# A change to a kernel

A Trainium2 kernel in Tile. Each change is traced through the code before it is run; then its result is given, and at the end why.

## The inputs

From the reference program:

~~~python
D_MODEL = 1024
BATCH = 1
SEQ = 512
DEPTH = 2
DEC_BATCH = 8
DEC_SEQ = 8
PAST_LEN = 4096
PAGE_SIZE = 128
N_MIXERS = 4
ALPHA = (2 * DEPTH) ** 0.25
BETA = (8 * DEPTH) ** -0.25
LN_EPS = 1e-5
RMS_EPS = 1e-5
S5_WIDTH = D_MODEL
S5_GROUP = 16
S5_GROUPS = S5_WIDTH // S5_GROUP
S5_STATE = 64
POOL_WIDTH = D_MODEL
POOL_WINDOWS = (2, 4, 8, 16)
POOL_GROUP = POOL_WIDTH // len(POOL_WINDOWS)
POOL_BUF = max(POOL_WINDOWS) - 1
CMLP_WIDTH = D_MODEL
CMLP_CHUNK = 128
CMLP_HEADS = 4
CMLP_HEAD_DIM = CMLP_WIDTH // CMLP_HEADS
SSD_INNER = 2 * D_MODEL
SSD_HEAD_DIM = 64
SSD_HEADS = SSD_INNER // SSD_HEAD_DIM
SSD_STATE = 128
SSD_GROUPS = 4
SSD_CONV = 4
SSD_CHUNK = 128
SSD_CONV_DIM = SSD_INNER + 2 * SSD_GROUPS * SSD_STATE
SSD_PROJ = SSD_INNER + SSD_CONV_DIM + SSD_HEADS
PEER_HEADS = 8
PEER_NKEYS = 128
PEER_EXPERTS = PEER_NKEYS * PEER_NKEYS
PEER_TOPK = 16
PEER_QDIM = 256
PEER_HALF = PEER_QDIM // 2
PEER_BLOCK = 128
kernel_name = 'hybrid_s5_pool_gmlp_ssd_peer_step'
~~~

The reference program's inputs, by name, type and shape:

~~~text
x_prompt: float32 [1, 512, 1024]
x_sample: float32 [8, 8, 1024]
state_s5_re: float32 [8, 64, 64]
state_s5_im: float32 [8, 64, 64]
state_pool: float32 [8, 15, 1024]
state_ssd_conv: float32 [8, 3, 3072]
state_ssd: float32 [8, 32, 64, 128]
s5_w_in: float32 [1024, 1024]
s5_a_re: float32 [64, 64]
s5_a_im: float32 [64, 64]
s5_log_dt: float32 [64]
s5_b_re: float32 [64, 64, 16]
s5_b_im: float32 [64, 64, 16]
s5_c_re: float32 [64, 16, 64]
s5_c_im: float32 [64, 16, 64]
s5_d: float32 [1024]
s5_w_glu: float32 [1024, 1024]
s5_b_glu: float32 [1024]
s5_w_out: float32 [1024, 1024]
pool_w_in: float32 [1024, 1024]
pool_w_grp: float32 [4, 256, 256]
pool_scale: float32 [1024]
pool_w_out: float32 [1024, 1024]
cmlp_w_in: float32 [1024, 2048]
cmlp_b_in: float32 [2048]
cmlp_ln_g: float32 [1024]
cmlp_ln_b: float32 [1024]
cmlp_w_s: float32 [4, 128, 128]
cmlp_b_s: float32 [4, 128]
cmlp_w_out: float32 [1024, 1024]
ssd_w_in: float32 [1024, 5152]
ssd_conv_w: float32 [4, 3072]
ssd_conv_b: float32 [3072]
ssd_dt_bias: float32 [32]
ssd_a_log: float32 [32]
ssd_d: float32 [32]
ssd_norm_g: float32 [2048]
ssd_w_out: float32 [2048, 1024]
ln1_g: float32 [2, 1024]
ln1_b: float32 [2, 1024]
ln2_g: float32 [2, 1024]
ln2_b: float32 [2, 1024]
peer_w_q: float32 [2, 1024, 2048]
peer_keys: float32 [2, 8, 2, 128, 128]
peer_u: float32 [2, 16384, 1024]
peer_v: float32 [2, 16384, 1024]
~~~

## The kernel

This version passes the check below. Parts that the changes do not touch are left out, as marked.

~~~python
from contextlib import ExitStack
import numpy as np
import concourse.bass as bass
import concourse.tile as tile
from concourse import mybir
F32 = mybir.dt.float32
F32R = mybir.dt.float32r
F16 = mybir.dt.float16
I32 = mybir.dt.int32
U32 = mybir.dt.uint32
AF = mybir.ActivationFunctionType
OP = mybir.AluOpType
X = mybir.AxisListType.X
PSUM = bass.MemoryType.PSUM
DRAM = bass.MemoryType.DRAM
D = 1024
KD = 8
SEQ = 512
NB = 8
TS = 64
NT = SEQ + TS
# ... lines 22 to 27 stand in the diff
GS = 16384.0
STEP = -1.0
NG = 12
CR0, CR, GC, PRE = -10.0, (4.5, 6.8), (2.0, 2.0), 1
NPO = 36
XB, WS, WG = 5, (3, 2), 3
# ... lines 34 to 43 stand in the diff
    def __init__(self, k, pool, srcs):
        self.k, self.pool, self.srcs = k, pool, srcs
        self.raw, self.hl = {}, {}
        self.nl = self.nh = self.ns = self.nu = 0
    def load(self, n):
        while self.nl < min(n, len(self.srcs)):
            src, nk = self.srcs[self.nl][:2]
            t = self.pool.tile([128, KD, 128], F32, name="wr", bufs=3)
            self.k.nc.sync.dma_start(t[:, :nk], src)
            self.raw[self.nl] = t[:, :nk]
            self.nl += 1
    def high(self, n):
        while self.nh < min(n, len(self.srcs)):
            self.load(self.nh + 1)
            nk = self.srcs[self.nh][1]
            h = self.pool.tile([128, KD, 128], F32R, name="wh", bufs=2)
            self.k.nc.scalar.activation(h[:, :nk], self.raw[self.nh], AF.Copy)
            self.hl[self.nh] = [h]
            self.nh += 1
    def split(self, n):
        self.high(n)
        while self.ns < min(n, len(self.srcs)):
            nk = self.srcs[self.ns][1]
            h, l = self.hl[self.ns][0], self.pool.tile([128, KD, 128], F32R, name="wl", bufs=2)
            e = self.k.nc.gpsimd if self.srcs[self.ns][2:] else self.k.nc.vector
            e.tensor_tensor(l[:, :nk], self.raw.pop(self.ns), h[:, :nk].bitcast(F32), op=OP.subtract)
            self.hl[self.ns].append(l)
            self.ns += 1
    def next(self, ahead=1):
# ... lines 73 to 89 left out
        return ws
    def ahead(self, low=True):
        self.high(self.nu + 1)
# ... lines 93 to 105 stand in the diff
        self.st, self.pre = {}, []
    def mm(self, out, lhsT, rhs, start, stop):
        self.nc.tensor.matmul(out, lhsT, rhs, start=start, stop=stop)
    def split(self, h, l, src):
        self.nc.scalar.activation(h, src, AF.Copy)
        self.nc.vector.tensor_tensor(l, src, h.bitcast(F32), op=OP.subtract)
    def pool(self, st, name, **kw):
        kw = dict(bufs=1, side="right", reuse_waits="tile") | kw
        return st.enter_context(self.tc.tile_pool(name=name, **kw))
    def ps(self):
        return self.psa.tile([128, 512], F32, name="pa")
    def psB(self):
        return self.psb.tile([128, 512], F32, name="pb")
    def run(self):
        with ExitStack() as ctx:
# ... lines 121 to 123 left out
            P = lambda name, bufs=1, **kw: ctx.enter_context(tc.tile_pool(name=name, bufs=bufs, **kw))
# ... lines 125 to 140 left out
    def consts(self):
        nc, c = self.nc, self.const
        V, G = nc.vector, nc.gpsimd
        it = c.tile([128, 128], I32, name="it")
        G.iota(it, pattern=[[1, 128]], base=0, channel_multiplier=-1)
        self.ident = c.tile([128, 128], F32, name="ident")
        V.tensor_scalar(self.ident, it, 0.0, None, op0=OP.is_equal)
# ... lines 148 to 150 left out
    def route_consts(self, c):
        nc = self.nc
        V, G = nc.vector, nc.gpsimd
        it2 = c.tile([128, 16], I32, name="it2")
        G.iota(it2, pattern=[[1, 16]], base=0, channel_multiplier=0)
# ... lines 156 to 162 left out
        nc, I, O = self.nc, self.I, self.O
# ... lines 164 to 178 left out
    def proj(self, outs, w, xh, xl, nk=KD, k0=0, ks=None):
        h, l = w
        for k in ks or range(nk):
            for i, (a, b) in enumerate(((h, xh), (h, xl), (l, xh))):
                for o, sl in outs:
                    self.mm(o, a[:, k, :], b[:, k0 + k, sl], k == 0 and i == 0, k == nk - 1 and i == 2)
    def exp_(self, out, x, p, tag):
        V = self.nc.vector
        n = x.shape[1]
        m, r, q = (p.tile([128, n], F32, name=f"{tag}{i}") for i in range(3))
        ti = p.tile([128, n], I32, name=f"{tag}i")
        yield V.tensor_scalar(r, x, 88.0, -87.0, op0=OP.min, op1=OP.max)
        yield V.tensor_scalar(m, r, 1.4426950408889634, MAGIC, op0=OP.mult, op1=OP.add)
        yield V.tensor_scalar(m, m, MAGIC, None, op0=OP.subtract)
        yield V.scalar_tensor_tensor(r, m, -0.693359375, r, op0=OP.mult, op1=OP.add)
        V.tensor_scalar(ti, m, 127.0, None, op0=OP.add)
        yield V.scalar_tensor_tensor(r, m, 2.12194440e-4, r, op0=OP.mult, op1=OP.add)
        V.tensor_scalar(ti, ti, 23, None, op0=OP.logical_shift_left)
# ... lines 197 to 199 left out
        yield V.scalar_tensor_tensor(out, q, 1.0, ti.bitcast(F32), op0=OP.add, op1=OP.mult)
    def sincos(self, sn, cs, ang, p):
        V = self.nc.vector
        n = ang.shape[1]
        m, r, z, s, c = (p.tile([128, n], F32, name=f"sc{i}") for i in range(5))
        yield V.tensor_scalar(m, ang, 0.15915494309189535, MAGIC, op0=OP.mult, op1=OP.add)
        yield V.tensor_scalar(m, m, MAGIC, None, op0=OP.subtract)
# ... lines 207 to 209 left out
        yield V.tensor_scalar(r, r, 0.5, None, op0=OP.mult)
        yield V.tensor_tensor(z, r, r, op=OP.mult)
# ... lines 212 to 219 left out
        V.scalar_tensor_tensor(s, s, 1.0, r, op0=OP.add, op1=OP.mult)
        yield V.scalar_tensor_tensor(c, c, -0.5, z, op0=OP.add, op1=OP.mult)
        V.scalar_tensor_tensor(cs, s, -2.0, s, op0=OP.mult, op1=OP.mult)
        yield V.tensor_scalar(c, c, 1.0, None, op0=OP.add)
        V.tensor_scalar(cs, cs, 1.0, None, op0=OP.add)
        yield V.scalar_tensor_tensor(sn, s, 2.0, c, op0=OP.mult, op1=OP.mult)
    def s5(self):
        tc, nc, I, O = self.tc, self.nc, self.I, self.O
        V, G, A, S = nc.vector, nc.gpsimd, nc.scalar, nc.sync
# ... lines 229 to 231 left out
        pc = LC.enter_context(tc.tile_pool(name="s5c", bufs=1, reuse_waits="tile"))
        pt = self.pool(RT, "s5e")
        p2 = self.pool(R2, "s5p")
# ... lines 235 to 240 left out
        def xload(k):
            xraw.append(p2.tile([128, NT], F32, name=f"xraw{k}"))
# ... lines 243 to 259 left out
        BT = LB.enter_context(tc.tile_pool(name="s5t", bufs=1, reuse_waits="tile")).tile([128, 64, 128], F32, name="BT")
# ... lines 261 to 289 left out
        def params():
            dt, mag, ang, sn, cs, lad = (small(k) for k in ("dt", "mag", "ang", "sn", "cs", "lad"))
            den, t1, t2 = (small(k) for k in ("den", "t1", "t2"))
# ... lines 293 to 398 left out
        p2 = self.pool(RH, "s5d")
# ... lines 400 to 421 left out
        def inputs(gps):
            for gp in gps:
# ... lines 424 to 429 left out
                ov = o[:, :4 * NC].rearrange("p (g r c) -> p c r g", g=2, r=2)
# ... lines 431 to 454 left out
        Tb.append(lt.tile([128, 16, 128], F32, name="T2"))
# ... lines 456 to 464 left out
        def steps(jobs):
# ... lines 466 to 498 left out
        gp_ = L0.enter_context(tc.tile_pool(name="s5g", bufs=1, reuse_waits="tile"))
# ... lines 500 to 507 left out
        def yload(m, p, n=2):
            yT[m] = p.tile([128, NT], F32, name="yT", bufs=n)
            S.dma_start(yT[m], dy[128 * m:128 * m + 128].rearrange("d t c -> d (t c)"))
# ... lines 511 to 513 left out
        for g0 in range(0, 64, 8):
            o = [self.ps(), self.ps()]
# ... lines 516 to 525 left out
            if g0 % 16 == 8:
                gs = slice(g0 - 8, g0 + 8)
# ... lines 528 to 531 left out
                for t in range(8):
                    (S if t % 2 else G).dma_start(dyv[t][:, gs, :], U8[16 * t:16 * t + 16, gs, :])
        for st in (R4, RH, RT, R1, R0):
# ... lines 535 to 543 stand in the diff
        gH = p5.tile([128, KD, NT], F32R, name="gH"); gL = p5.tile([128, KD, NT], F32R, name="gL")
        for m in range(KD):
# ... lines 546 to 551 left out
            if m == 1:
                self.W.split(self.W.nu + 2)
        self.route_consts(per)
        def states():
            hf = HF.rearrange("p a r g -> p (a r) g")
            for a0, n in ((0, 2), (2, 4), (6, 4), (10, 4), (14, 4)):
# ... lines 558 to 560 left out
                hT = p5.tile([32, 4, 128], F32, name="hT", bufs=2)
                A.activation(hT[:, :n, :].rearrange("p a b -> p (a b)"), o[:32, :128 * n], AF.Copy)
                for a in range(n):
                    nm = "s5_re" if a % 2 == 0 else "s5_im"
                    dst = O[nm + "_p"][0] if a0 == 0 else O[nm + "_s"][(a0 + a - 2) // 2]
                    G.dma_start(dst.rearrange("(g r) p -> g (r p)", r=2), hT[:, a, :])
# ... lines 567 to 579 left out
        for m in range(KD):
            outs = lambda o: [(o[q][:, :288], slice(288 * q, 288 * q + 288)) for q in range(2)]
            if m < 2:
                if m == 0:
                    first = [(self.W.next(), [self.ps(), self.ps()]) for _ in range(2)]
                    for ks in (range(2), range(2, 4), range(4, 6)):
                        for w, o in first:
                            self.proj(outs(o), w, gH, gL, ks=ks)
                w, o = first[m]
                self.proj(outs(o), w, gH, gL, ks=range(6, KD))
            else:
                w, o = self.W.next(), [self.ps(), self.ps()]
                self.proj(outs(o), w, gH, gL)
            self.W.ahead()
# ... lines 594 to 596 left out
            if m == 1:
                self.x_load(I["x0"])
# ... lines 599 to 606 left out
        L0.close()
        self.out_proj(0)
# ... lines 609 to 617 stand in the diff
        self.nc.sync.dma_start(self.x012, src[:, :3])
        self.nc.sync.dma_start(self.x34, src[:, 3:])
# ... lines 620 to 622 left out
    def out_load(self, wsrc, layer, p):
        def part(i):
            t = p.tile([128, 512], F32, name="wor", bufs=6)
# ... lines 626 to 628 left out
        ln = self.ln_load("ln1", layer, *(p.tile([128, D], F32, name=n) for n in ("gain", "bias")))
        self.wo = part, parts, ln, {}, p
    def out_split(self, n, p):
        part, parts, ln, hl, _ = self.wo
        while len(hl) < min(n, 16):
# ... lines 634 to 638 left out
            if len(parts) < 16:
                parts.append(part(len(parts)))
    def out_proj(self, layer):
        nc, I = self.nc, self.I
# ... lines 643 to 645 left out
        part, parts, ln, hl, _ = self.wo
        def res(tt):
            for half in range(2):
# ... lines 649 to 656 left out
                xs = self.X(tt)[:, 512 * half:512 * half + 512]
# ... lines 658 to 664 left out
        nc, I = self.nc, self.I
# ... lines 666 to 672 left out
    def layer_norm(self, tt, ln, p, name="rs"):
        V = self.nc.vector
        x = self.X(tt)
        v = p.tile([128, 5], F32, name=name, bufs=2)
# ... lines 677 to 681 left out
        yield V.tensor_scalar(yi, ve.bitcast(I32), 1, None, op0=OP.arith_shift_right)
        yield V.tensor_scalar(yi, yi, -1, 0x1ef759df, op0=OP.mult, op1=OP.add)
        for _ in range(3):
            yield V.scalar_tensor_tensor(t, y, ve, y, op0=OP.mult, op1=OP.mult)
            yield V.scalar_tensor_tensor(y, t, 1.5, y, op0=OP.add, op1=OP.mult)
        yield V.scalar_tensor_tensor(x, x, y, ln[1], op0=OP.mult, op1=OP.add)
    def early(self, a, b, ps=None):
        w, o = self.W.next(), (ps or self.ps)()
        self.proj([(o[:, :b - a], slice(a, b))], w, self.xH, self.xL)
        self.pre.append((w, o, a, b))
        if len(self.pre) == 1:
            self.W.ahead()
    def projected(self):
        if self.pre:
            w, o, a, b = self.pre.pop(0)
            c, d = (b, NT) if a == 0 else (0, a)
            outs = [(self.ps()[:, :d - c], slice(c, d))]
# ... lines 699 to 705 stand in the diff
        V = self.nc.vector
        mv = p.tile([128, 3, 2], F32, name="mv")
        v, y, t = (p.tile([128, 3], F32, name=n) for n in ("v4", "y4", "t4"))
        yi = y.bitcast(I32)
        def chain(s):
# ... lines 711 to 714 left out
            for _ in range(3):
# ... lines 716 to 721 left out
        def done(tt):
# ... lines 723 to 725 left out
            if transposed:
                tr[tt] = self.transpose_x(tt, True)
# ... lines 728 to 734 stand in the diff
        for tt in range(2):
            prod(tt)
            if transposed:
                for _ in tr[3 + tt]:
# ... lines 739 to 741 left out
            for _ in res(tt):
# ... lines 743 to 745 left out
        if transposed:
            self.early(ND, NT, self.psB)
            self.early(ND, NT, self.psB)
        two, one, last = chain(slice(0, 2)), chain(slice(2, 3)), res(2)
        next(two)
        for tt in range(2):
            centre(tt)
            next(two)
        for _ in last:
            next(two, None)
        V.bn_aggr(mv[:, 2], self.st.pop(2))
        for _ in two:
# ... lines 758 to 765 left out
        for _ in one:
# ... lines 767 to 779 left out
        for _ in res(0):
            pass
        for tt in range(5):
# ... lines 783 to 797 left out
        for _ in prev:
            pass
    def transpose_x(self, tt, wide=False):
        cols = slice(128 * tt, 128 * tt + 128)
        q = []
        for k0 in (0, 4):
# ... lines 804 to 808 left out
        for k0, o in zip((0, 4), q):
            h = self.xH[:, k0:k0 + 4, cols]
            yield self.nc.vector.tensor_tensor(self.xL[:, k0:k0 + 4, cols], o.rearrange("p (k t) -> p k t", k=4), h.bitcast(F32), op=OP.subtract)
    def pool_mixer(self):
        tc, nc, I, O = self.tc, self.nc, self.I, self.O
        V, G, A, S = nc.vector, nc.gpsimd, nc.scalar, nc.sync
# ... lines 815 to 820 left out
        cp = p.tile([128, KD, 16 + SEQ], F32, name="cp")
        cs = p.tile([128, KD, NB, 24], F32, name="cs")
        sp = p.tile([128, KD, NB, 15], F32, name="sp")
        ci = p.tile([128, 16], I32, name="ci")
        G.iota(ci, pattern=[[1, 16]], base=1, channel_multiplier=0)
# ... lines 826 to 836 left out
        pH = p.tile([128, KD, NT], F32R, name="pH"); pL = p.tile([128, KD, NT], F32R, name="pL")
        def windows(g, m0, nm):
            ms, out = slice(m0, m0 + nm), []
            for buf, n, dst0 in ((cp, SEQ, 0), (cs, 8, SEQ)):
                sh = [128, 2, 16 + SEQ] if buf is cp else [128, 2, NB, 24]
                src, cut = buf[:, ms], lambda t, a, b: t[:, :, a:b] if buf is cp else t[:, :, :, a:b]
                cur = src
                for j in range(g + 1):
                    d = 1 << j
                    lo = 16 - ((2 << g) - (2 << j))
                    nx = p.tile(sh, F32, name=f"win{dst0}", bufs=2)[:, :nm]
                    V.tensor_tensor(cut(nx, lo, 16 + n), cut(cur, lo, 16 + n), cut(cur, lo - d, 16 + n - d), op=OP.add)
                    cur = nx
                po = p.tile([128, 2, n] if buf is cp else [128, 2, NB, n], F32, name=f"po{dst0}", bufs=2)[:, :nm]
                V.scalar_tensor_tensor(po, cut(cur, 16, 16 + n), 1.0 / (2 << g), cut(src, 16, 16 + n), op0=OP.mult, op1=OP.subtract)
                if buf is cp:
                    t = p.tile([128, 2, 16], F32, name="po16", bufs=2)[:, :nm]
                    V.tensor_tensor(t, cur[:, :, 16:32], rc[:, g:g + 1, :].to_broadcast([128, nm, 16]), op=OP.mult)
# ... lines 855 to 857 left out
                w_ = n if buf is cp else TS
                sp_ = pH[:, ms, dst0:dst0 + w_], pL[:, ms, dst0:dst0 + w_], po
                out.append(lambda sp_=sp_: self.split(*sp_))
            return out
        late = []
# ... lines 863 to 872 stand in the diff
        rt = p.tile([128, KD, NB, 8], F32, name="rt")
        G.tensor_copy(rt, cs[:, :, :, 16:])
        def rows():
            for sample, n in ((False, 16), (True, TS)):
                row = p.tile([TS, D], F32, name="row", bufs=1)
                for h in range(2):
                    o = self.ps()
                    for a in range(4):
                        m = 4 * h + a
                        t = cp[:, m, SEQ:]
# ... lines 883 to 885 left out
                    A.activation(row[:n, 512 * h:512 * h + 512], o[:n, :], AF.Copy)
                if not sample:
                    S.dma_start(O["pool_p"][0], row[1:16, :])
                else:
                    for b in range(NB):
                        S.dma_start(O["pool_s"][b, 7:15, :], row[8 * b:8 * b + 8, :])
        self.out_load(I["pw_out"], 1, po_)
        for m in range(KD):
# ... lines 894 to 899 left out
                rows()
                self.out_split(WS[1], po_)
# ... lines 902 to 915 stand in the diff
        st2.close()
        self.out_proj(1)
        st.close()
    def peer(self, layer):
        tc, nc, I = self.tc, self.nc, self.I
        V, G, A, S = nc.vector, nc.gpsimd, nc.scalar, nc.sync
        st, rt, rk, rq, ct, lg = (ExitStack() for _ in range(6))
# ... lines 923 to 925 left out
        acc = pg.tile([128, 2, D], F32, name="acc")
        pgr = []
        gs = self.gather(layer, pg, pgr, gidx, ggate, acc)
        GD = self.dram.tile([8, 128, 128, 32], F32, name=f"GD{layer}")
        SD = self.dram.tile([128, 128, ND], F32, name=f"SD{layer}")
        XD = self.dram.tile([128, 3, D], F32, name=f"XD{layer}")
        p2 = self.pool(rt, "pr2")
        S.dma_start(XD, self.x012)
        xT = self.per.tile([128, KD, ND], F32, name="x012")
        pr = self.pool(rk, "pr")
        it = pr.tile([128, 128], I32, name="it")
        G.iota(it, pattern=[[1, 128]], base=0, channel_multiplier=0)
        self.iota2 = p2.tile([128, 128, 2], F16, name="iota2")
        A.activation(self.iota2, it[:, :, None].to_broadcast([128, 128, 2]), AF.Copy)
        tops_ = [[pr.tile([128, 2, 4, 4, 16] if q < 2 else [128, 5, 8, 16], dt, name=f"{n}{q}") for q in (0, 2)]
                 for n, dt in (("tv", F32), ("ti", U32))]
        tv, ti = (lambda tt, c, t=t: t[0][:, c // 4, tt, c % 4] if c < 8 else t[1][:, tt, c - 8] for t in tops_)
        LG = ExitStack()
        kept, pv, pe2, place, Gt, vraw = {}, [], [], [], {}, {}
# ... lines 945 to 956 left out
        def kload(q):
            keys[q] = pq.tile([128, 4, 128], F32, name="keys", bufs=2)
            S.dma_start(keys[q], I["keysT"][layer][:, 4 * q:4 * q + 4])
# ... lines 960 to 962 left out
        def scores(c, q):
            o = [self.psB(), self.psB()]
            sc = pq.tile([128, 4, 128], F32, name="sc", bufs=3)
            k, r = keys[c // 4][:, c % 4, :], slice(c % 4 // 2 * 64, c % 4 // 2 * 64 + 64)
            for tt in range(4):
                self.mm(o[0][:, 128 * tt:128 * tt + 128], q[:, 128 * tt:128 * tt + 128], k, True, True)
            self.mm(o[1][r, :128], q[:, SEQ:], k, True, True)
            A.activation(sc.rearrange("p a b -> p (a b)"), o[0], AF.Copy)
            if c % 4 < 2:
                sc4[c % 4] = pq.tile([128, 128], F32, name="sc4", bufs=4)
            A.activation(sc4[c % 2][r], o[1][r, :128], AF.Copy)
            return sc, sc4[c % 2]
        def tops(c, sc):
            sets = [(sc[0][:, tt], tv(tt, c), ti(tt, c)) for tt in range(4)]
            if c % 4 > 1:
                sets.append((sc[1],) + tuple(t[1][:, 4, 2 * (c // 4) + c % 2] for t in tops_))
            self.top16(sets)
        prev = prev2 = None
        for c in range(16):
            outs = self.projected()
# ... lines 983 to 989 stand in the diff
                s_ = (c - 1, scores(c - 1, prev))
                if c % 4 == 0 and c < 12:
                    kload(c // 4 + 1)
            q = pq.tile([128, NT], F32, name="q", bufs=2)
            for o, cols in outs:
                A.activation(q[:, cols], o, AF.Copy)
            if prev2:
                tops(*prev2)
                self.scored = c - 2
                for _ in range(PA):
                    if self.half or next(bg) == STEP:
# ... lines 1001 to 1008 left out
        pgr.append(self.pool(lg, "grow", side="left"))
        NA = 4
        def gtile(a):
            if a // NA not in Gt:
                t = place[0][:, D * (a // NA % 2):D * (a // NA % 2) + D].rearrange("p (k a t) -> p k a t", k=8, t=32)
                a0 = a // NA * NA
                S.dma_start(t.rearrange("p k a t -> p k (a t)"), GD[:, :, a0:a0 + NA, :].rearrange("k b a t -> b k (a t)"))
                Gt[a // NA] = t
            return Gt[a // NA][:, :, a % NA, :]
        def vload(n):
            if n < 128 and n not in vraw:
                t = pv[0].tile([128, D], F32, name="vr", bufs=3)
                S.dma_start(t, I[f"peer_v{layer}"][128 * n:128 * n + 128, :])
# ... lines 1022 to 1025 left out
        credit, gcredit, done = CR0, 0.0, False
        NP, last = 0, None
        def spill():
            n, o = last
# ... lines 1030 to 1036 stand in the diff
            if w is None:
                self.proj([(o[:, :ND], slice(0, ND))], self.W.next(), self.xH, self.xL)
# ... lines 1039 to 1044 stand in the diff
            NP += 1
            if self.gready:
                gcredit += GC[len(pv)]
            while gcredit >= 1:
# ... lines 1049 to 1052 left out
            while credit > 0 and not done:
                c = next(bg, None)
                if c is None:
                    done = True
                elif c == STEP:
# ... lines 1058 to 1064 stand in the diff
        pe = self.pool(ct, "pe")
        pe2.append(self.pool(ct, "pe2"))
        place.append(self.per.tile([128, 3 * D], F32, name="x012"))
        gtile(0)
        ab = [self.ps() for _ in range(6)]
        spilled = set(ORDER[:NP])
# ... lines 1071 to 1073 left out
        def gload(n):
            nonlocal nsd
            if n < 128 and seq[n][0] == "s" and seq[n][1] not in sraw:
                g = place[0][:, 2 * D + ND * (nsd % 2):2 * D + ND * (nsd % 2) + ND]
                nsd += 1
                S.dma_start(g, SD[seq[n][1]])
                sraw[seq[n][1]] = g
        def spare(n):
            return pgr[0].tile([128, D], F32, name="grow", bufs=5)[:, :n].bitcast(F32R)
        def vsplit(n):
            if n < 128 and n not in vhl:
                if n > LAST:
                    h, l = spare(D), spare(D)
                else:
                    h, l = (pe.tile([128, D], F32R, name=k, bufs=2) for k in ("vh", "vl"))
                self.split(h, l, vraw[n])
                vhl[n] = (h, l)
        def sstep():
            w = self.W.next()
            o = self.psB()
            self.proj([(o[:, :ND], slice(0, ND))], w, self.xH, self.xL)
            self.W.ahead()
            g = pe.tile([128, ND], F32, name="g", bufs=PRE + 1)
            A.activation(g, o[:, :ND], AF.Gelu_apprx_tanh)
            return g
        def weights(n, g, between=lambda: None):
# ... lines 1100 to 1108 stand in the diff
                wh, wl = (pe2[0].tile([128, ND], F32R, name=k, bufs=2) for k in ("wwh", "wwl"))
            A.activation(wh, g, AF.Copy)
            between()
            V.tensor_tensor(wl, g, wh.bitcast(F32), op=OP.subtract)
            return wh, wl
        def pull(most):
            nonlocal pulled
            while most and pulled < min(nsteps, before + (nsteps - before) * share / (total * GE)):
# ... lines 1117 to 1119 left out
        def vprod(ns, ws, tiles=range(3)):
            for tt in tiles:
                ts = slice(128 * tt, 128 * tt + 128)
                for n, (wh, wl) in zip(ns, ws):
                    h, l = vhl[n]
                    for i, (a, b) in enumerate(((wh, h), (wh, l), (wl, h))):
                        for q in range(2):
# ... lines 1127 to 1149 stand in the diff
            self.ln_load("ln2", layer, *ln)
            yield
            yield
            yield from self.layer_norm(3, ln, pe)
            out(3)
        def tile4():
            t = pgr[0].tile([128, D], F32, name="grow", bufs=5)
            for q in range(2):
                S.dma_start(t[64 * q:64 * q + 64], acc[64 - 64 * q:128 - 64 * q, 1])
            for _ in range(S4[0]):
                yield
            yield V.scalar_tensor_tensor(t, self.X(4), ALPHA, t, op0=OP.mult, op1=OP.add)
            yield V.tensor_tensor(self.X(4), t, acc[:, 1], op=OP.add)
            for h in range(2):
# ... lines 1164 to 1174 stand in the diff
            if n < LAST:
                vprod((n,), (wt,))
            share += SW if seq[n][0] == "s" else 1.0
            if n + 1 < 128:
                kind, a = seq[n + 1]
# ... lines 1180 to 1185 stand in the diff
                    pass
                four = tile4()
            if pulled > 257 + GB and n >= S3:
                next(three, None)
            if four:
                for _ in range(S4[1]):
                    next(four, None)
        assert four is not None
        for g in (three, four):
# ... lines 1195 to 1201 stand in the diff
            self.x_store(self.dbg[f"x2_{layer}"])
        ct.close()
# ... lines 1204 to 1207 left out
        V = self.nc.vector
# ... lines 1209 to 1218 left out
    def routing(self, tops, p, pr, p2, rk, gidx, ggate, GD, kept, begin, ending):
        nc = self.nc
        V, A, S = nc.vector, nc.scalar, nc.sync
        st = ExitStack()
        out = [pr.tile([128, 5, 128], F32, name=n) for n in ("i1", "i2", "gate")]
        tv, ti = tops
# ... lines 1225 to 1231 stand in the diff
        i1, i2, gate = out
        yield from unit(slice(3, 5))
        for u, c in ((0, slice(0, 128)), (1, slice(64, 128))):
            f = p2.tile([128, 128], F32, name="idf")
            V.scalar_tensor_tensor(f[:, c], i1[:, 3 + u, c], 128.0, i2[:, 3 + u, c], op0=OP.mult, op1=OP.add)
            o = slice(64 * u + c.start, 64 * u + c.stop)
# ... lines 1238 to 1241 left out
        iT = p.tile([128, ND // 8, 2, 8], F16, name="iT")
        gT = p.tile([128, ND // 8, 2, 8], F16, name="gT")
# ... lines 1244 to 1249 stand in the diff
                    nc.tensor.transpose(o[:, 128 * a:128 * a + 128], t[:, tt], self.ident)
                ts = slice(16 * tt, 16 * tt + 16)
                ov = o[:, :384].rearrange("p (q c t) -> p q c t", q=3, t=8)
                A.activation(iT[:, ts, 0], ov[:, 0], AF.Copy)
                A.activation(iT[:, ts, 1], ov[:, 1], AF.Copy)
                A.activation(gT[:, ts, 0], ov[:, 2], AF.Copy, scale=GS)
                V.scalar_tensor_tensor(gT[:, ts, 1], ov[:, 2], GS, gT[:, ts, 0], op0=OP.mult, op1=OP.subtract)
        rk.close()
        yield STEP
        sh = [128, 2, 4, 128, 2]
        ph = self.pool(st, "hots")
        stgs = kept[0] = begin().tile([128, 3, 128, 32], F32, name="stg")
        bcs = lambda t, i: t[:, i].rearrange("p q (u t) -> p q u t", t=2)[:, :, :, None, :].to_broadcast(sh)
        def hots(i):
            t = ph.tile([128, 3, 4, 128, 2], F16, name="BA", bufs=HB)
            V.tensor_tensor(t[:, 1:], self.iota2[:, None, None].to_broadcast(sh), bcs(iT, i), op=OP.is_equal)
            return t
        def gated(i, t):
            V.tensor_tensor(t[:, :2], t[:, 1:2].to_broadcast(sh), bcs(gT, i), op=OP.mult)
        ready = []
        for i in range(47 + HB):
            if i < 48:
                ready.append(hots(i))
            if 0 < i < 49:
                gated(i - 1, ready[-2 if i < 48 else -1])
            j = i - HB + 1
# ... lines 1276 to 1282 stand in the diff
                        parts = [(s2, slice(0, 128))]
                AH, AL, Bm = (ready[0][:, q] for q in range(3))
                ready.pop(0)
                for t4 in range(2):
                    o = self.ps()
                    for t in range(4):
                        d = o[:, 128 * t:128 * t + 128]
                        u, r = divmod(4 * t4 + t, 2)
                        self.mm(d, Bm[:, u, :, r], AH[:, u, :, r], True, False)
# ... lines 1292 to 1305 stand in the diff
        n8 = nt * nh
        T = lambda n, w, dt=F32: p.tile([128, 8, w], dt, name=n)[:, :n8]
        v = tv.rearrange("p t (h s) k -> p (t h) s k", s=2)
        ids = p.tile([128, 8, 2, 16], F16, name="ids")[:, :n8]
        V.tensor_copy(ids, ti.rearrange("p t (h s) k -> p (t h) s k", s=2))
        cand = T("cand", 50)
        for a0, na in ((0, 1), (1, 1), (2, 1), (3, 1), (4, 1), (5, 3), (8, 8)):
# ... lines 1313 to 1315 left out
            V.tensor_tensor(cand[:, :, o:o + na * n].rearrange("p h (a b) -> p h a b", b=n),
                            v[:, :, 0, a0:a0 + na, None].to_broadcast(sh), v[:, :, 1, None, 0:n].to_broadcast(sh), op=OP.add)
# ... lines 1318 to 1327 left out
        V.tensor_tensor(gt, bs, bs[:, :, 0:1].to_broadcast([128, n8, 16]), op=OP.subtract)
        dI = T("dI", 16, F16)
        V.tensor_copy(dI[:, :, 0], ids[:, :, 0, 0])
        V.tensor_tensor(dI[:, :, 1:], ids[:, :, 0, 1:], ids[:, :, 0, :15], op=OP.subtract)
# ... lines 1332 to 1338 stand in the diff
        flat = lambda t: t.rearrange("p (t h) k -> p t (h k)", t=nt)
        def total(t, o):
            n = 16
            while n > 2:
# ... lines 1343 to 1346 left out
        cb = lambda t: t[:, None, None, :].to_broadcast(sh)
# ... lines 1348 to 1351 left out
        yield from total(prod, flat(b))
        V.tensor_tensor(b, jf, b, op=OP.subtract)
        V.tensor_reduce(sm, gt, axis=X, op=OP.add)
# ... lines 1355 to 1361 stand in the diff
        yield from total(prod, out[0])
        V.tensor_tensor(hot, rep, cb(self.iota16), op=OP.is_equal)
        V.tensor_tensor(prod, hot, ids[:, :, 1, None, :].to_broadcast(sh), op=OP.mult)
        yield 2.3 * x
        yield from total(prod, out[1])
        yield 0.3
    def gather(self, layer, p, pr, gidx, ggate, acc):
        nc, I = self.nc, self.I
        V, A = nc.vector, nc.scalar
        act = p.tile([128, 192], F32, name="gact")
        def rows(table, u, j):
            t = pr[0].tile([128, D], F32, name="grow", bufs=5)
# ... lines 1374 to 1387 left out
        for b in range(len(batches) + 1):
            for k in range(GB):
# ... lines 1390 to 1392 left out
                if b:
                    if k == 0:
                        u, j0 = batches[b - 1][0]
                        sl = slice(128 * u + j0, 128 * u + j0 + GB)
# ... lines 1397 to 1399 left out
            if b < len(batches):
                u, j0 = batches[b][0]
                sl = act[:, 128 * u + j0:128 * u + j0 + GB]
                A.activation(sl, sl, AF.Gelu_apprx_tanh)
def prep(inputs):
    a = {k: np.asarray(v) for k, v in inputs.items()}
    C = np.ascontiguousarray
    X = np.concatenate([a["x_prompt"][0], a["x_sample"].reshape(TS, D)], 0)
# ... lines 1408 to 1450 left out
    I = {n: nc.dram_tensor("in_" + n, v.shape, mybir.dt.from_np(v.dtype), kind="ExternalInput").ap() for n, v in arrays.items()}
# ... lines 1452 to 1459 left out
~~~

## The check

Each version is built for the chip and then run in the instruction-level simulator with its race detector on. The run must end, and the outputs must be finite and agree with the reference within bounds. A version can fail by a data race, a semaphore race, a deadlock, NaN or inf, wrong values, a read of memory that it has not written, or a refusal by the build. The simulator fills memory that was never written with NaN and refuses most reads of bytes that still belong to an earlier tile. Tile gives a tile its slot at its first write; tiles of one tag take their slots in the order in which the code first writes them, while other ready work may be reordered; a deadlock over slots is found when the kernel is built. The race detector takes semaphore waits and drains, with what follows from them, as order. Queue order serves between TensorE's matmuls and transposes, except in the row-tile case below; on another engine it does not order a compute instruction's write after an earlier compute instruction's read, whatever the distance. It also counts as data races, when nothing orders them, two engines on one PSUM bank and 32-partition quadrant, reads included; two matmuls from different row tiles of one tiling mode into one bank and quadrant; and two Pool instructions in which different Q7 cores both read or both write the same 16 partitions, the cores being counted from each operand's start partition. A wait on an engine's compute instruction covers its earlier compute instructions. Most reads of SBUF or PSUM bytes last written under another tensor's name are refused, padding included.

## Change 1, to the kernel above

~~~diff
--- before.py
+++ after.py
@@ -22,6 +22,7 @@
 NC = 72
 ND = 384
 NX = 640
+NH = NT // 2
 ALPHA = float(4.0 ** 0.25)
 EPS = 1e-5
 MAGIC = 12582912.0
@@ -34,10 +35,12 @@
 PA, HB = 6, 3
 SW = 0.55
 BT, GB, HC, PW = 1, 32, 2.0, (1,)
-GE, S3, S4, LAST = 0.96, 98, (4, 8), 125
+GE, S3, S4, LAST = 0.96, 98, (8, 8), 125
 VL = (43, 44, 45)
 UL = {3: 0, 5: 4, 6: 6, 7: 7}
 ORDER = [a for a in range(128) if (a + 1) * NPO // 128 > a * NPO // 128]
+NU = 45
+ORDER += [a for a in range(2, 128) if a not in ORDER][:NU - NPO]
 ORDER += [a for a in range(128) if a not in ORDER]
 OFF = [0, 16, 24, 29, 33, 36, 38, 40] + list(range(42, 50))
 class Weights:
@@ -93,13 +96,6 @@
         if low:
             self.split(self.nu + 1)
         self.load(self.nu + 3)
-class Columns:
-    def __init__(self, main):
-        self.main, self.tail = main, None
-    def __getitem__(self, i):
-        p, k, cols = i
-        a, b = cols.start or 0, cols.stop
-        return self.main[p, k, a:b] if b <= ND else self.tail[p, k, a - ND:b - ND]
 class K:
     def __init__(self, tc, I, O, dbg=None):
         self.tc, self.nc, self.I, self.O, self.dbg = tc, tc.nc, I, O, dbg or {}
@@ -535,9 +531,8 @@
             st.close()
         per = self.per = self.ctx.enter_context(tc.tile_pool(name="per", bufs=1, side="right", reuse_waits="tile"))
         self.x34 = per.tile([128, 2, D], F32, name="x34")
-        self.xH, self.xL = (Columns(per.tile([128, KD, ND], F32R, name=n)) for n in ("xH", "xL"))
+        self.xH, self.xL = (per.tile([128, KD, NX], F32R, name=n) for n in ("xH", "xL"))
         self.x_tile()
-        self.tails()
         oH, oL = self.xH, self.xL
         pw = self.pool(R0, "s5w")
         p5 = L1.enter_context(tc.tile_pool(name="s5f", bufs=1, reuse_waits="tile"))
@@ -609,9 +604,6 @@
         R0.close()
     def x_tile(self):
         self.x012 = self.per.tile([128, 3, D], F32, name="x012")
-    def tails(self):
-        for t, n in ((self.xH, "xHt"), (self.xL, "xLt")):
-            t.tail = self.per.tile([128, KD, NX - ND], F32R, name=n)
     def X(self, tt):
         return self.x012[:, tt] if tt < 3 else self.x34[:, tt - 3]
     def x_load(self, src):
@@ -699,7 +691,7 @@
             self.proj(outs, w, self.xH, self.xL)
             outs.insert(0 if a == 0 else 1, (o[:, :b - a], slice(a, b)))
         else:
-            outs = [(self.ps()[:, :b - a], slice(a, b)) for a, b in ((0, ND), (ND, NT))]
+            outs = [(self.ps()[:, :b - a], slice(a, b)) for a, b in ((0, NH), (NH, NT))]
             self.proj(outs, self.W.next(), self.xH, self.xL)
         return outs
     def finish(self, res, ln, p, then, transposed, prod):
@@ -728,7 +720,6 @@
                 next(tr[tt])
         tr = {}
         if transposed:
-            self.tails()
             for tt in (3, 4):
                 tr[tt] = self.transpose_x(tt)
             next(tr[3])
@@ -863,10 +854,11 @@
         for m in range(KD):
             outs = self.projected()
             self.W.ahead()
-            (a, _), (b, _) = outs
-            A.activation(cp[:, m, 16:16 + ND], a, AF.Copy)
-            A.activation(cp[:, m, 16 + ND:], b[:, :SEQ - ND], AF.Copy)
-            A.activation(cs[:, m, :, 16:], b[:, SEQ - ND:NT - ND].rearrange("p (b t) -> p b t", b=NB), AF.Copy)
+            (a, sa), (b, sb) = outs
+            mid = sb.start
+            A.activation(cp[:, m, 16:16 + mid], a, AF.Copy)
+            A.activation(cp[:, m, 16 + mid:], b[:, :SEQ - mid], AF.Copy)
+            A.activation(cs[:, m, :, 16:], b[:, SEQ - mid:NT - mid].rearrange("p (b t) -> p b t", b=NB), AF.Copy)
             for f in late:
                 f()
             late = windows(m // 2, m - 1, 2) if m % 2 and m < 7 else windows(3, 6, 1) if m == 6 else []
@@ -902,14 +894,14 @@
             if m % 4 == 0:
                 w = self.W.next()
             o = [self.ps(), self.ps()]
-            self.proj([(o[0][:, :ND], slice(0, ND)), (o[1][:, :NT - ND], slice(ND, NT))], [t[:, 2 * (m % 4):] for t in w], pH, pL, nk=2, k0=2 * (m // 2))
+            self.proj([(o[0][:, :NH], slice(0, NH)), (o[1][:, :NT - NH], slice(NH, NT))], [t[:, 2 * (m % 4):] for t in w], pH, pL, nk=2, k0=2 * (m // 2))
             if m % 4 == 0:
                 self.W.ahead()
             s_ = sc[:, m:m + 1]
-            for t, c in ((o[0][:, :ND], slice(0, ND)), (o[1][:, :SEQ - ND], slice(ND, SEQ))):
+            for t, c in ((o[0][:, :NH], slice(0, NH)), (o[1][:, :SEQ - NH], slice(NH, SEQ))):
                 A.activation(oH[:, m, c], t, AF.Copy, scale=s_)
                 V.scalar_tensor_tensor(oL[:, m, c], t, s_, oH[:, m, c].bitcast(F32), op0=OP.mult, op1=OP.subtract)
-            o2 = o[1][:, None, SEQ - ND:NT - ND].to_broadcast([128, 2, TS])
+            o2 = o[1][:, None, SEQ - NH:NT - NH].to_broadcast([128, 2, TS])
             h2, l2 = (t[:, m, SEQ:NX].rearrange("p (r t) -> p r t", r=2) for t in (oH, oL))
             A.activation(h2, o2, AF.Copy, scale=s_)
             V.scalar_tensor_tensor(l2, o2, s_, h2.bitcast(F32), op0=OP.mult, op1=OP.subtract)
@@ -983,7 +975,7 @@
             self.W.ahead()
             if 0 < c < 4:
                 ks = slice(3 * c - 3, min(3 * c, KD))
-                G.tensor_tensor(xT[:, ks], *(t.main[:, ks].bitcast(F32) for t in (self.xH, self.xL)), op=OP.add)
+                G.tensor_tensor(xT[:, ks], *(t[:, ks, :ND].bitcast(F32) for t in (self.xH, self.xL)), op=OP.add)
             if layer == 0:
                 next(self.pt, None)
             if prev:
@@ -1030,7 +1022,7 @@
             g = p2.tile([128, ND], F32, name="g", bufs=2)
             A.activation(g, o[:, :ND], AF.Gelu_apprx_tanh)
             A.dma_start(SD[ORDER[n]], g)
-        while not done or NP < NPO:
+        while not done or NP < NU:
             credit += CR[len(pv)]
             o = self.psB() if pv else self.ps()
             w = self.W.next_raw()
@@ -1039,6 +1031,8 @@
             else:
                 for k in range(KD):
                     self.mm(o[:, :ND], w[:, k, :], xT[:, k, :], k == 0, k == KD - 1)
+            if NP == NU - 1:
+                self.W.ahead()
             if last:
                 spill()
             last = (NP, o)
@@ -1058,7 +1052,7 @@
                     break
                 else:
                     credit -= c
-        self.W.ahead()
+        assert NP == NU, (NP, NU)
         spill()
         before = pulled
         rt.close()
@@ -1100,9 +1094,9 @@
             a = seq[n][1]
             v = g.rearrange("p (k t) -> p k t", k=12)
             V.tensor_tensor(v[:, :8], v[:, :8], gtile(a), op=OP.mult)
-            V.tensor_tensor(v[:, 8], v[:, 8], kept[1][a // 64][:, a % 64], op=OP.mult)
+            V.tensor_tensor(v[:, 8], v[:, 8], kept[1][a // 64][:, a % 64 // 8, a % 8], op=OP.mult)
             V.tensor_tensor(v[:, 9:], v[:, 9:], kept[0][:, :, a], op=OP.mult)
-            if n == LAST + 1:
+            if n == LAST + 2:
                 both = spare(2 * ND)
                 wh, wl = both[:, :ND], both[:, ND:]
             else:
@@ -1127,23 +1121,23 @@
                             self.mm(ab[2 * tt + q], a[:, ts], b[:, 512 * q:512 * q + 512], n == 0 and i == 0, n == 127 and i == 2)
         for n in range(3):
             vload(n)
-            if n < 2:
-                gload(n)
+            gload(n)
         fr = {}
         fn = [n for n in range(128) if seq[n][0] == "f"]
-        nxt = PRE if fn[0] < 2 else 0
+        nxt = 2
         share, total = 0.0, SW * NP + 128 - NP
+        vsplit(0)
         for n in fn[:nxt]:
             fr[n] = sstep()
-        vsplit(0)
         wt = weights(0, fr.pop(0) if seq[0][0] == "f" else sraw.pop(seq[0][1]))
         ln = [kept[0][:, q, :32].rearrange("p a t -> p (a t)") for q in range(2)]
         out = lambda tt: None if layer == 0 else S.dma_start(self.O["y"][:, tt], self.X(tt))
         def ffn(tt):
             for h in range(2):
                 xs = self.X(tt)[:, 512 * h:512 * h + 512]
+                xi = xs if tt else x0[0][:, 512 * h:512 * h + 512]
                 o = ab[2 * tt + h] if tt < 3 else acc[:, tt - 3, 512 * h:512 * h + 512]
-                yield V.scalar_tensor_tensor(xs, xs, ALPHA, o, op0=OP.mult, op1=OP.add)
+                yield V.scalar_tensor_tensor(xs, xi, ALPHA, o, op0=OP.mult, op1=OP.add)
                 yield self.stats(tt, h, pe)
         def tile3():
             yield from ffn(3)
@@ -1164,11 +1158,13 @@
                 yield self.stats(4, h, pe)
             yield from self.layer_norm(4, ln, pe, "rs4")
             out(4)
-        three, four, lasts = tile3(), None, []
+        three, four, lasts, x0 = tile3(), None, [], []
         for n in range(128):
             vload(n + 3)
             gload(n + 2)
             vsplit(n + 1)
+            if n >= LAST - 1:
+                vsplit(n + 2)
             if nxt < len(fn) and fn[max(0, nxt - PRE + 1)] <= n + 2:
                 fr[fn[nxt]] = sstep()
                 nxt += 1
@@ -1180,6 +1176,9 @@
                 wt = weights(n + 1, fr.pop(n + 1) if kind == "f" else sraw.pop(a), lambda: pull(BT))
                 if n + 1 >= LAST:
                     lasts.append(wt)
+            if n == LAST:
+                x0.append(pgr[0].tile([128, D], F32, name="grow", bufs=5))
+                S.dma_start(x0[0], XD[:, 0])
             pull(nsteps)
             if pulled == nsteps and four is None:
                 for _ in gs:
@@ -1195,7 +1194,7 @@
             for _ in g:
                 pass
         self.x_tile()
-        for tt in range(3):
+        for tt in (1, 2):
             S.dma_start(self.x012[:, tt], XD[:, tt])
         self.finish(ffn, ln, pe, out, layer == 0, lambda tt: vprod(range(LAST, 128), lasts, (tt,)))
         if f"x2_{layer}" in self.dbg:
@@ -1225,7 +1224,7 @@
         for g in range(2):
             while self.scored < 4 * g + 3:
                 yield STEP
-            yield from self.stage2(tv[0][:, g], ti[0][:, g], p2, [t[:, :4, 32 * g:32 * g + 32] for t in out])
+            yield from self.stage2(tv[0][:, g], ti[0][:, g], p2, [t[:, :4, 32 * g:32 * g + 32] for t in out], 1 + g)
         self.half = 1
         yield 0.0
         unit = lambda ts: self.stage2(tv[1][:, ts], ti[1][:, ts], p2, [t[:, ts, 64:] for t in out])
@@ -1244,6 +1243,8 @@
         for t0, t1 in ((0, 2), (2, 3)):
             yield from unit(slice(t0, t1))
             yield STEP
+            if t1 == 3:
+                yield STEP
             for tt in range(t0, t1):
                 o = self.ps()
                 for a, t in enumerate(out):
@@ -1276,7 +1277,7 @@
             if j >= 0:
                 if j % 4 == 0:
                     if j // 4 == 8:
-                        kept[1] = [self.per.tile([128, 64, 32], F32, name=n) for n in ("xHt", "xLt")]
+                        kept[1] = [t[:, :, ND:].bitcast(F32).rearrange("p k (a t) -> p k a t", t=32) for t in (self.xH, self.xL)]
                         parts = [(kept[1][0], slice(0, 64)), (kept[1][1], slice(64, 128))]
                     else:
                         s2 = stgs[:, j // 4 % 3]
@@ -1292,14 +1293,22 @@
                         self.mm(d, Bm[:, u, :, r], AL[:, u, :, r], False, True)
                     t0 = 8 * (j % 4) + 4 * t4
                     for d, sl in parts:
-                        A.activation(d[:, :, t0:t0 + 4].rearrange("p a t -> p t a"), o.rearrange("p (t a) -> p t a", t=4)[:, :, sl], AF.Copy, scale=1.0 / GS)
+                        ov = o.rearrange("p (t a) -> p t a", t=4)[:, :, sl]
+                        if sl.stop - sl.start == 128:
+                            d = d[:, :, t0:t0 + 4].rearrange("p a t -> p t a")
+                        else:
+                            d = d[:, :, :, t0:t0 + 4].rearrange("p k a t -> p t k a")
+                            ov = ov.rearrange("p t (k a) -> p t k a", k=8)
+                        A.activation(d, ov, AF.Copy, scale=1.0 / GS)
                 if j % 4 == 3:
                     if j // 4 < 8:
                         S.dma_start(GD[j // 4], s2)
             ending(i)
             yield HC
+            if i < 2:
+                yield STEP
         st.close()
-    def stage2(self, tv, ti, p, out):
+    def stage2(self, tv, ti, p, out, steps=1):
         nc = self.nc
         V, A = nc.vector, nc.scalar
         nt, nh = tv.shape[1], tv.shape[2] // 2
@@ -1332,7 +1341,8 @@
         yield 0.7 * x
         sh = [128, n8, 16, 16]
         rep, hot, prod = (p.tile([128, 8, 16, 16], F16, name=k)[:, :n8] for k in ("rep", "hot", "prod"))
-        yield STEP
+        for _ in range(steps):
+            yield STEP
         A.activation(rep, jf[:, :, :, None].to_broadcast(sh), AF.Copy)
         A.activation(gt, gt, AF.Exp)
         heads = lambda t: t.rearrange("p (t h) k -> p t h k", t=nt)
@@ -1355,7 +1365,8 @@
         V.reciprocal(sm, sm)
         V.tensor_tensor(out[2].rearrange("p t (h k) -> p t h k", k=16), heads(gt), heads(sm).to_broadcast([128, nt, nh, 16]), op=OP.mult)
         yield 0.6 * x
-        yield STEP
+        for _ in range(steps):
+            yield STEP
         A.activation(rep, b[:, :, :, None].to_broadcast(sh), AF.Copy)
         V.tensor_tensor(prod, hot, dI[:, :, None, :].to_broadcast(sh), op=OP.mult)
         yield 1.2 * x
~~~

### Trace

1. Hunks in order.
 - Constants: `NH` = 288 is new, S4 becomes (8, 8), and `NU = 45` puts nine more indices at the front of `ORDER`.
 - `Columns`: the class and `tails()` go. xH and xL become single [128, 8, 640] F32R tiles.
 - `projected` and the pool mixer: the splits move from 384 to 288.
 - xT: its source is now `t[:, ks, :ND]`.
 - Spill loop: it runs to `NU`, calls `W.ahead()` at NP == 44, and asserts NP == NU.
 - `weights`: it indexes a 4-D `kept[1]`, and the spare pair moves from n = 126 to n = 127.
 - Prologue: three gloads, and `nxt = 2`.
 - Tag `grow`: a new tile `x0` is loaded from `XD[:, 0]`, and `ffn(0)` reads it. The final x012 reload covers tiles 1 and 2 only.
 - Main loop: one extra vsplit near the end.
 - Routing: more STEP yields. `kept[1]` becomes a view of xH and xL from column 384.

2. Space in `per`. Before, each of xH and xL took 8·384·4 = 12288 bytes plus a tail of 8·256·4 = 8192 bytes. Now each takes 8·640·4 = 20480 bytes. The total is unchanged.

3. Does the 288 split index correctly?
 - Without a pre-projected pair, `outs` is (0,288) and (288,576), so mid = 288. cp receives 16..303 from a and 224 columns from b. The cs source is b[:, 224:288], which is 64 = 8·8.
 - With a pair from `early(ND, NT, ...)`, c,d = 0,384 and mid = 384. cp takes 384 columns, then 128, and cs takes b[:, 128:192].
 - The second pool projection uses 288 fp32 columns per PSUM tile, or 1152 bytes, inside a 2 KiB bank. `o2` is o[1][224:288], 64 columns broadcast to two.
 The shapes hold on both paths.

4. Is the `kept[1]` view right? Columns 384..639 are 256 = 8·32, so the view is [128, 8 k, 8 a, 32 t], holding 64 experts per tile.
 - Writer at j = 32: `d` becomes [p, 4 t, 8 k, 8 a], and `ov` is 64 columns split into k = 8 and a = 8. Both have three free dimensions.
 - Reader for a = 77: tile 1, a%64 = 13, so k = 1 and a' = 5. The writer put 64 + 8·1 + 5 = 77 there.
 ScalarE may write this SBUF view, and VectorE may read it.

5. Can the view overwrite activations that are still wanted? In the peer phase, columns 384..575 feed only the query projections. The spill steps and `sstep` read :384. The c-loop stops pulling `bg` once `self.half` is set, which is before `hots`, so in code order the writes at i ≥ 34 follow every query projection. xT reads :384. For layer 0, `transpose_x(3)` and `transpose_x(4)` write these columns again after `weights(127)` in the code. All of these accesses are now on one tile, so Tile tracks each read against the later write. The name is also the same for writer and reader.

6. SD buffers at the start. With an ascending seq (its lines are left out, but gtile's two halves need it), seq[0] and seq[1] are "f", and 2..14 are "s".
 - Prologue: `gload(2)` takes buffer 0 (nsd 0).
 - n = 0: gload(2) is skipped, since the key is present.
 - n = 1: gload(3) takes buffer 1, and weights(2) pops buffer 0.
 - n = 2: gload(4) reuses buffer 0, after weights(2) in the code.
 Each buffer has been consumed before it is refilled. The two together take 768 of 1024 columns.

7. The `g` tag has PRE + 1 = 2 slots. The prologue makes g for 0 and 1, and weights(0) consumes the first. The next "f" is 15: the test `fn[nxt] <= n + 2` passes at n = 13, when g for 1 is long gone. In a run of "f", g(n+2) is made while only g(n+1) waits. Two slots suffice.

8. `vsplit` at the tail. n = 124 splits 125 and 126, and vload(126) and vload(127) were issued at n = 123 and n = 124. n = 125 splits 127. Live `vr` tiles are 125, 126 and 127, which is three of three. `wwh` and `wwl` serve 124, 125 and 126. The slot of 124 frees after `vprod((124,))`, which comes before weights(125) in the code. n = 127 uses the spare.

9. The `grow` tag has 5 slots. First writes run in this order: h126, l126, h127, l127, x0, then `both` for n = 127. That is six tiles, none of which has had its last reader by then. Is this a cycle? x0 frees after `ffn(0)`, which needs ab[0] and ab[1] complete, and those need the n = 127 matmuls that read `both`. h127 and l127 also wait for it. So `both` can only take a slot of h126 or l126.

10. The readers of h126 and l126 are the n = 126 matmuls for tt = 0, 1 and 2. Their weights are in `pe2`, not in the spare, since `LAST + 2` moved the spare to 127. Their targets are separate ab tiles. The tt = 1 and tt = 2 matmuls of 125 and 126 need no n = 127 result and no new slot. They stand later in the code than the blocked tt = 0, n = 127 matmul, but ready work may be reordered, so they can be placed first. h126 and l126 then release and `both` is written. Only strict code order on TensorE would close the cycle. This is the tightest place. tile4's own `grow` tile waits on acc and its own chain, not on these products.

11. x0 itself. XD was filled from x012 before xT replaced it, and the tracked DRAM tile orders the load. `ffn(0)` writes X(0) from x0 before stats reads it. Tiles 1 and 2 are still loaded, so no column of x012 is read unwritten. `tile3` calls with tt = 3, which keeps `xs`; x0 is appended before `finish`.

12. Spill count. ORDER's first 45 entries are 36 + 9, with no duplicates. The loop cannot exit below 45, and the assert fails only if bg lasts beyond 45. Each added STEP ends a trip, and the count also depends on left-out yields, so it cannot be formed here. `W.ahead()` at NP = 44 comes after the last weight is taken, so no raw spill step follows it unless NP passes 45.

13. Forecast. The most exposed places are the sixth `grow` tile, where a slot deadlock is possible but not forced, and the exact-count assert. The riskiest new access is the write through `kept[1]` into xH columns, and `kept[1] = [t[:, :, ND:]...` on a tracked tile closes it. No printed line forces a failure, so a pass is expected.

Verdict before the run: it passes the check (chance of passing: 77 in 100).

### Result

The version deadlocked.

~~~text
DeadlockException: Deadlock detected!
Tile x012_15368 (needed by I-15369, InstDMACopy from kernel.py::1198) is waiting for a slot of tag 'x012' (without tag= or offset=, a tile's tag is its name) of pool 'per' (bufs=1); all of that tag's slots are held by x012_7055.
Tile grow_15365 (needed by I-15366, InstActivation from kernel.py::1104) is waiting for a slot of tag 'grow' (without tag= or offset=, a tile's tag is its name) of pool 'grow' (bufs=5); all of that tag's slots are held by grow_15278, grow_15279, grow_15349, grow_15350, grow_15360.
If the tiles on a line above must be live at the same time, raise bufs= for their tag or give some of them another tag.
  line 1464, in kernel: with tile.TileContext(nc) as tc:
~~~

## Trying a fix

The `grow` line concerns `grow_15365`, wanted by the activation that writes `both` in `weights(127)`. Recounted from the code, the five holders are h and l of 126, h and l of 127, and `x0`. Step 9 counted this sixth tile; step 10's early release of 126 did not happen. The pair of 126 is read until the tt = 2 products, and `x0` until `ffn(0)`, which needs the n = 127 products that read `both`. The x012 line follows: `weights(127)` still has to read `place[0]`. The added `x0.append(pgr[0].tile(...` set it off. A repair must keep `x0` out of `grow`. `kept[0]` outlives `finish` as home of `ln`, and its third block's first 32 experts hold exactly D elements, so no space is added.

~~~diff
--- before.py
+++ after.py
@@ -1178,5 +1178,5 @@
                     lasts.append(wt)
             if n == LAST:
-                x0.append(pgr[0].tile([128, D], F32, name="grow", bufs=5))
+                x0.append(kept[0][:, 2, :32].rearrange("p a t -> p (a t)"))
                 S.dma_start(x0[0], XD[:, 0])
             pull(nsteps)
~~~

The tail now needs four `grow` tiles for 126 and 127 plus `both`, five in five slots; tile4's own tile has its last use at about n = 123. `both` can be written, `weights(127)` ends and `place[0]` frees x012. The new load at n = 125 overwrites experts 0 to 31 of block 2, which an ascending seq, likely as for `ln`, has finished reading. Tile orders that load after those reads. A hidden race in the merged xH and xL remains the main risk. Chance of passing: 83 in 100.

The patched version was refused by the build.

~~~text
DOES NOT COMPILE: [INTERNAL_ERROR] [NCC_INLA001] Unhandled exception with message: === BIR verification failed ===
Reason: Instruction output is consumed by FP32r matmult I-2401 but is not rounded to FP32r
Instruction: I-6505
Opcode: Activation
Instruction Source: (Activation: I-6505)Source Kernel "kernel:"File "kernel.py",line 1302
Output index: 0
Argument AP:
Access Pattern: [[5120,128],[1,4],[640,8],[32,8]]
Offset: 384
Memory Location: {xH_1696}@SB<0,175936>(128x20480)#Internal DebugInfo: <xH_1696||[128, 8, 640]>
[cut]
~~~

### A second try, on top of the first

The run got past slot allocation: the first fault is gone, and a build refusal that it hid now shows. I-6505 is the Activation at line 1302, the gate write in `routing`. Its access pattern has row 5120, offset 384 and steps 640, 32 and 8: this is the `kept[1]` view of xH from column ND. The added `.bitcast(F32)` makes an unrounded float32 output in `xH_1696`, which FP32r matmult I-2401 consumes. The xL view has the same slip. Before, the names xHt and xLt gave the gates tiles of their own. The message is cut after the `Memory Location` line. A repair can use a float32 home; writing F32R would round gates. Two `gtile` halves and two SD buffers take 2816 of the 3072 columns of `place[0]`. The other 256 hold two groups of 4 experts by 32 tokens, so block 8 can pass through GD like blocks 0 to 7.

~~~diff
--- before.py
+++ after.py
@@ -919,5 +919,5 @@
         pgr = []
         gs = self.gather(layer, pg, pgr, gidx, ggate, acc)
-        GD = self.dram.tile([8, 128, 128, 32], F32, name=f"GD{layer}")
+        GD = self.dram.tile([9, 128, 128, 32], F32, name=f"GD{layer}")
         SD = self.dram.tile([128, 128, ND], F32, name=f"SD{layer}")
         XD = self.dram.tile([128, 3, D], F32, name=f"XD{layer}")
@@ -1005,5 +1005,7 @@
                 t = place[0][:, D * (a // NA % 2):D * (a // NA % 2) + D].rearrange("p (k a t) -> p k a t", k=8, t=32)
                 a0 = a // NA * NA
-                S.dma_start(t.rearrange("p k a t -> p k (a t)"), GD[:, :, a0:a0 + NA, :].rearrange("k b a t -> b k (a t)"))
+                S.dma_start(t.rearrange("p k a t -> p k (a t)"), GD[:8, :, a0:a0 + NA, :].rearrange("k b a t -> b k (a t)"))
+                u0 = 2 * D + 2 * ND + 32 * (a0 % (2 * NA))
+                S.dma_start(place[0][:, u0:u0 + 32 * NA], GD[8][:, a0:a0 + NA, :].rearrange("b a t -> b (a t)"))
                 Gt[a // NA] = t
             return Gt[a // NA][:, :, a % NA, :]
@@ -1095,5 +1097,6 @@
             v = g.rearrange("p (k t) -> p k t", k=12)
             V.tensor_tensor(v[:, :8], v[:, :8], gtile(a), op=OP.mult)
-            V.tensor_tensor(v[:, 8], v[:, 8], kept[1][a // 64][:, a % 64 // 8, a % 8], op=OP.mult)
+            u0 = 2 * D + 2 * ND + 32 * (a % (2 * NA))
+            V.tensor_tensor(v[:, 8], v[:, 8], place[0][:, u0:u0 + 32], op=OP.mult)
             V.tensor_tensor(v[:, 9:], v[:, 9:], kept[0][:, :, a], op=OP.mult)
             if n == LAST + 2:
@@ -1277,10 +1280,5 @@
             if j >= 0:
                 if j % 4 == 0:
-                    if j // 4 == 8:
-                        kept[1] = [t[:, :, ND:].bitcast(F32).rearrange("p k (a t) -> p k a t", t=32) for t in (self.xH, self.xL)]
-                        parts = [(kept[1][0], slice(0, 64)), (kept[1][1], slice(64, 128))]
-                    else:
-                        s2 = stgs[:, j // 4 % 3]
-                        parts = [(s2, slice(0, 128))]
+                    s2 = stgs[:, j // 4 % 3]
                 AH, AL, Bm = (ready[0][:, q] for q in range(3))
                 ready.pop(0)
@@ -1293,14 +1291,7 @@
                         self.mm(d, Bm[:, u, :, r], AL[:, u, :, r], False, True)
                     t0 = 8 * (j % 4) + 4 * t4
-                    for d, sl in parts:
-                        ov = o.rearrange("p (t a) -> p t a", t=4)[:, :, sl]
-                        if sl.stop - sl.start == 128:
-                            d = d[:, :, t0:t0 + 4].rearrange("p a t -> p t a")
-                        else:
-                            d = d[:, :, :, t0:t0 + 4].rearrange("p k a t -> p t k a")
-                            ov = ov.rearrange("p t (k a) -> p t k a", k=8)
-                        A.activation(d, ov, AF.Copy, scale=1.0 / GS)
+                    A.activation(s2[:, :, t0:t0 + 4].rearrange("p a t -> p t a"), o.rearrange("p (t a) -> p t a", t=4), AF.Copy, scale=1.0 / GS)
                 if j % 4 == 3:
-                    if j // 4 < 8:
+                    if j // 4 < 9:
                         S.dma_start(GD[j // 4], s2)
             ending(i)
~~~

Neither xH nor xL now gets a float32 write, and block 8 keeps full precision. It is staged in slot 2 of `stg`, free until block 11, and stored to `GD[8]`. The column count closes exactly: 2048 + 768 + 256 = 3072. No yield is touched, so the count 45 stands. The risks are a left-out use of `kept[1]` or of the last 256 columns, and a further fault hidden so far, such as a race or wrong values. Chance of passing: 77 in 100.

The patched version passed the check.

The pass confirms that both refusals are gone and that the printed columns of `place[0]` suffice; the patched version was not run on a chip. It cures both faults. In the refused write's access pattern the steps after the row are 1, 640 and 32; the 8 listed among the steps above is a count. That a repair "must keep `x0` out of `grow`" is too strict: the message also offers a larger `bufs` for the tag, which was not tried. That tile4's own tile is last used at about n = 123 rests on left-out lines. It gives up the in-SBUF `kept[1]` view: block 8 takes a store to DRAM and reloads. That `weights(127)` "still has to read `place[0]`" holds after its gate products only if `seq[127]` is "s", which rests on left-out lines, as does the ascending order. No run tested a hunk of the second patch alone.

## Why change 1 failed

The first rule is the message's: the first write of a tile needs a slot of its tag, and a full tag stops the build when no holder can release. Before the change, x0 did not exist, and the two pairs and `both` filled the five slots of `grow` exactly.

x0 was held by a second loop as well. `ffn(0)` writes `X(0)` in the new x012 tile, which takes the slot of `place[0]`. Expert 127 is among the first 36 entries of `ORDER`, which are spilled, since 128·36//128 = 36 exceeds 127·36//128 = 35, so if `seq` ends with it, its `g` lies in `place[0]`.

The second rule is the compiler's: an Activation output that an FP32r matmult consumes has to be rounded to FP32r by the instruction that writes it. The refusal names a matmult numbered before the write, so the demand appears to go by the tile and not by which values reach the matmult. Separate float32 tiles for the gates met it before the change.

On a chip. The build stops while the instructions are being ordered, so no program exists and nothing reaches a chip.

The trace in hindsight. Step 10 went wrong. Step 9 had counted six `grow` tiles correctly, and step 10 then relied on "ready work may be reordered, so they can be placed first". That work may be reordered does not show that these matmuls may be.

Steps 9 and 11 tied x0 only to `ab[0]`, `ab[1]` and the DRAM load. Step 11 saw that `ffn(0)` writes `X(0)`, but neither step followed that write to the new x012 tile, whose only slot `place[0]` still holds. `g = place[0][...]` in `gload` showed this second loop, given the ascending `seq` that step 6 had already assumed.

Steps 4, 5 and 13 checked the `kept[1]` view for indices, engines and order, and step 13 held that a tracked tile closes it. None asked what `.bitcast(F32)` means for a writer into an F32R tile that feeds matmuls. Elsewhere the printed bitcasts of xH and xL to F32 are on reads.

Step 12's concern, the assert `NP == NU`, did not fire: the patched version passes with it in place.

To carry over. When a change adds a tile to a full tag, list the tiles live at the next first write and follow each one's last reader, including the slot of that reader's output tile. Do not close an excess of one over `bufs` on a reordering before checking that nothing pins that engine's order, as `tc.manual_schedule` does. When a change turns a tile into a view of another, check the dtype of each write against what the other tile's readers demand.
